# A change to a kernel

A Trainium2 kernel in Tile. Each change is traced through the code before it is run; then its result is given, and at the end why.

## The inputs

From the reference program:

~~~python
D_MODEL = 1024
BATCH = 1
SEQ = 1024
DEPTH = 1
N_META = 16
D_MIX = D_MODEL
EPS = 1e-6
DIFF_HEADS = 4
DIFF_QK_DIM = 64
DIFF_V_DIM = 2 * DIFF_QK_DIM
DIFF_WIDTH = DIFF_HEADS * DIFF_V_DIM
ATTN_BLOCK = 128
REL_BUCKETS = 32
REL_MAX_DIST = 128
HGRN_HEADS = 4
HGRN_EXPAND = 128
HGRN_WIDTH = D_MIX - DIFF_WIDTH
HGRN_HEAD_V = HGRN_WIDTH // HGRN_HEADS
HGRN_KDIM = HGRN_HEADS * HGRN_EXPAND
HGRN_CHUNK = 16
COL_SIZES = [DIFF_HEADS * 2 * DIFF_QK_DIM,
             DIFF_HEADS * 2 * DIFF_QK_DIM,
             DIFF_WIDTH,
             HGRN_KDIM,
             HGRN_KDIM,
             HGRN_WIDTH,
             HGRN_WIDTH]
IN_COLS = sum(COL_SIZES)
SPLITS = [int(s) for s in np.cumsum(COL_SIZES)[:-1]]
D_FF = 2816
CONV_WIDTH = 3
kernel_name = "hymba_diffattn_hgrn2_convffn_layer"
_drawn_inputs = setup_inputs
def setup_inputs(seed: int = 0) -> dict:
    key = jax.random.key(seed)
    ks = jax.random.split(key, 17)
    f32 = jnp.float32
    def nrm(k, shape, s):
        return jax.random.normal(k, shape, f32) * s
    def gain(k, shape):
        return 1.0 + 0.02 * jax.random.normal(k, shape, f32)
    return {
        "x": nrm(ks[0], (BATCH, SEQ, D_MODEL), 1.0),
        "meta_tokens": nrm(ks[1], (N_META, D_MODEL), 1.0),
        "rel_bias_table": nrm(ks[2], (REL_BUCKETS, DIFF_HEADS), 0.5),
        "hgrn_lb_logits": nrm(ks[3], (DEPTH + 1, HGRN_KDIM), 0.1),
        "ln_mix_pre": gain(ks[4], (DEPTH, D_MODEL)),
        "ln_mix_post": gain(ks[5], (DEPTH, D_MODEL)),
        "w_in": nrm(ks[6], (DEPTH, D_MODEL, IN_COLS), D_MODEL ** -0.5),
        "diff_lambda": nrm(ks[7], (DEPTH, 4, DIFF_QK_DIM), 0.1),
        "diff_subln": gain(ks[8], (DEPTH, DIFF_V_DIM)),
        "hgrn_gnorm": gain(ks[9], (DEPTH, HGRN_HEAD_V)),
        "w_out": nrm(ks[10], (DEPTH, D_MIX, D_MODEL), D_MIX ** -0.5),
        "ln_ffn_pre": gain(ks[11], (DEPTH, D_MODEL)),
        "ln_ffn_post": gain(ks[12], (DEPTH, D_MODEL)),
        "w_ffn_up": nrm(ks[13], (DEPTH, D_MODEL, 2 * D_FF), D_MODEL ** -0.5),
        "ffn_conv_w": nrm(ks[14], (DEPTH, CONV_WIDTH, 2 * D_FF), CONV_WIDTH ** -0.5),
        "ffn_conv_b": nrm(ks[15], (DEPTH, 2 * D_FF), 0.01),
        "w_ffn_down": nrm(ks[16], (DEPTH, D_FF, D_MODEL), D_FF ** -0.5),
    }
def setup_inputs(seed=0):
    import zlib
    import numpy as np
    out = dict(_drawn_inputs(seed))
    spreads = {}
    factors = {'ln_mix_post': 3.299,
     'diff_subln': 4.154,
     'hgrn_gnorm': 5.17,
     'ln_ffn_pre': 3.39,
     'ln_ffn_post': 4.999,
     'ffn_conv_b': 6.939}
    for name, (base, spread) in spreads.items():
        noise = np.random.default_rng([zlib.crc32(name.encode()), seed]).standard_normal(out[name].shape)
        drawn = base * np.exp(spread * noise) if base else spread * noise
        out[name] = __import__('jax').numpy.asarray(drawn.astype(out[name].dtype))
    for name, factor in factors.items():
        out[name] = (out[name] * factor).astype(out[name].dtype)
    return out
~~~

## The kernel

This version passes the check below. Parts that the changes do not touch are left out, as marked.

~~~python
import math
from contextlib import ExitStack, nullcontext
import concourse.bass as bass
import concourse.tile as tile
from concourse import mybir
from concourse._compat import with_exitstack
from concourse.masks import make_identity
F32 = mybir.dt.float32
F32R = mybir.dt.float32r
U8 = mybir.dt.uint8
AF = mybir.ActivationFunctionType
ALU = mybir.AluOpType
AX = mybir.AxisListType
PSUM = bass.MemoryType.PSUM
P = 128
META = 16
SEQ = 1024
L = META + SEQ
D = 1024
KD = D // P
DFF = 2816
NF = DFF // P
HEADS = 4
NBLK = 9
EPS = 1e-6
BIG = 9.0e18
NEG = -3.0e38
GROUPS = [(0, 3), (3, 6), (6, 9)]
WN = [258, 256]
C0 = [0, 514]
FA, FH, FO = 840, 800, 740
WR = 4
def start(i):
    return 0 if i == 0 else META + P * (i - 1)
def rows(i):
    return META if i == 0 else P
def place(t):
    return t + (0 if t < start(3) else 16)
class Ordered:
    def __init__(self, tc, engine, state):
        self.tc, self.engine, self.state = tc, engine, state
    def __getattr__(self, name):
        call = getattr(self.engine, name)
        def issue(*args, **kw):
            ins = call(*args, **kw)
            return self.tc.keep_in_program_order(ins) if self.state["ordered"] else ins
        return issue
def interleave(dense, sides, fill, lead=0):
    sides = list(sides)
    live = True
    def feed(budget):
        nonlocal live
        while live and budget > 0:
            c = next(dense, False)
            if c is False:
                live = False
            elif c is None:
                return
            else:
                budget -= c
    feed(lead)
    while sides:
        for s in list(sides):
            c = next(s, False)
            if c is False:
                sides.remove(s)
                continue
            feed(fill * (c or 1))
    feed(1e12)
@with_exitstack
def layer_kernel(ctx: ExitStack, tc: tile.TileContext, x, meta, xt, table, lbl, gpre, gpost, win,
# ... lines 72 to 74 left out
    V, A = Ordered(tc, nc.vector, state), Ordered(tc, nc.scalar, state)
    G = Ordered(tc, nc.gpsimd, state)
    T, SY = nc.tensor, nc.sync
    def pool(name, bufs, side="left", space=None):
        kw = {"side": side} if space is None else {"space": space}
        cm = tc.tile_pool(name=name, bufs=bufs, reuse_waits="tile", **kw)
        return cm, cm.__enter__()
    def close(*cms):
        for cm in cms:
            cm.__exit__(None, None, None)
# ... lines 85 to 91 left out
    def const(shape, name, dt=F32):
        return cp.tile(shape, dt, tag=name, name=name)
    ident = const([P, P], "ident")
# ... lines 95 to 110 left out
    hsc = dp.tile([SEQ, D], F32, tag="hsc", name="hsc")
    gsc = dp.tile([DFF, SEQ], F32, tag="gsc", name="gsc")
    tsc = dp.tile([4, DFF // 2, 512], F32, tag="tsc", name="tsc")
    msc = dp.tile([NBLK, P, 2, KD * P], F32, tag="msc", name="msc")
    rsc = dp.tile([HEADS, P * 384], F32, tag="rsc", name="rsc")
    def ps_in(name):
        return pp.tile([P, 512], F32, tag="ip", name=name, bufs=deep["ip"])
    def ps_m(name):
        return pp.tile([P, 512], F32, tag="m", name=name, bufs=deep["m"])
    def ps_s(name):
        return pp.tile([P, 2, 512], F32, tag="S", name=name)
    def split(hi, lo, raw, eng=None, after=None):
        A.copy(hi, raw)
        with nullcontext() if after is None else tc.issue_after(after.ins):
            low = (eng or G).tensor_tensor(lo, raw, hi.bitcast(F32), op=ALU.subtract)
        if eng in (None, G):
            lows.append(low)
        return low
    def load_split(src, name, where=None, bufs=4):
        raw = wp.tile([P, 512], F32, tag="wr", name=f"wr_{name}", bufs=WR)
        hi = (where or wp).tile([P, 512], F32R, tag="wh", name=f"wh_{name}", bufs=bufs)
        lo = (where or wp).tile([P, 512], F32R, tag="wl", name=f"wl_{name}", bufs=bufs)
        last_load.append(SY.dma_start(raw, src))
        split(hi, lo, raw)
        return hi, lo
    def rstd_of(dst, ss, n):
        A.activation(dst, ss, AF.Ln, bias=eps[: dst.shape[0]], scale=1.0 / n)
        return A.activation(dst, dst, AF.Exp, scale=-0.5)
    mx_cm, mxp = pool("mix", 1)
    MIX = {"X0": 2064, "X1": 2176, "X2": 2080}
    def mix_tile(tag, dt, name):
        return mxp.tile([P, MIX[tag]], dt, tag=tag, name=name)
    def gap(where, name, n):
        where.tile([P, n // 4], F32, tag=name, name=name, bufs=1)
    def long_tile(name):
        return mix_tile("X0", F32, name)
    def parts_tile(name):
        return mxp.tile([P, 2, 384], F32R, tag="ms", name=f"ms{name}", bufs=2)
    def parts_store(k, b0, b1, m, off):
        n = b1 - b0
        for l in range(2):
            SY.dma_start(msc[b0:b1, :, l, P * k:P * k + P].rearrange("b p c -> p b c"),
                         m[:, l, off:off + P * n].bitcast(F32).rearrange("p (b c) -> p b c", c=P))
    at_cm, atp = pool("at", 1)
    gap(atp, "edge", 64)
    ahi, alo = (atp.tile([P, KD, P * NBLK], F32R, tag=t, name=t) for t in ("ahi", "alo"))
    last_load, lows = [], []
    def down_sums():
        def quarter_of(k, r, c):
            kk = k + NF // 2 * r
            return wdown[P * kk: P * (kk + 1), 512 * c: 512 * (c + 1)]
        def add(j, k, src):
            with tc.issue_after(lows[-1].ins):
                G.dma_start(tsc[j][P * k: P * (k + 1)], src, accum_op=ALU.add, max_dma_last_dim=512)
        def copies(k):
            for j, r, c in ((0, 0, 1), (2, 1, 1), (1, 1, 1), (3, 1, 0)):
                with tc.issue_after(last_load[-1].ins):
                    SY.dma_start(tsc[j][P * k: P * (k + 1)], quarter_of(k, r, c))
        def firsts(k):
            add(0, k, quarter_of(k, 0, 0))
            add(2, k, quarter_of(k, 0, 1))
# ... lines 172 to 181 left out
    z_cm, zp = pool("pre", 2, "right")
    def load_m(m, name, where=None, bufs=4):
        return [load_split(win[m][:, 512 * c: 512 * (c + 1)], f"{name}_{c}", where, bufs) for c in range(2)]
    def proj_group(g, parts, name, evac):
        b0, b1 = GROUPS[g]
        t0, t1 = start(b0), start(b1 - 1) + P
        n = t1 - t0
        pt = ps_in(f"pi_{name}_{g}")
        for k in range(KD):
            yield from proj_step(pt[:, :n], parts, k, t0, t1, lambda: evac(g, b0, b1, t0, t1, pt[:, :n]))
    def proj_step(pt, parts, k, t0, t1, evac):
        cost = max(115.0, 0.42 * (t1 - t0))
        hi, lo = parts[k // 4]
# ... lines 195 to 204 left out
    gcol = zp.tile([P, KD], F32, tag="gcol", name="gcol", bufs=1)
    ones = zp.tile([P, P], F32, tag="ones", name="ones", bufs=1)
    G.memset(ones, 1.0)
    xr = []
    def open_xt(g):
        b0, b1 = GROUPS[g]
        w = KD * (start(b1 - 1) + P - start(b0))
        raw = mix_tile("X1", F32, "xr0") if g == 0 else zp.tile([P, w], F32, tag=f"xr{g}", name=f"xr{g}", bufs=1)
        xr.append(raw[:, :w].rearrange("p (k t) -> p k t", k=KD))
    def span(g):
        b0, b1 = GROUPS[g]
        return start(b0), start(b1 - 1) + P
    def load_xt(g, k0, k1):
        t0, t1 = span(g)
        SY.dma_start(xr[g][:, k0:k1], xt[:, KD * t0 + (t1 - t0) * k0:KD * t0 + (t1 - t0) * k1].rearrange("p (k t) -> p k t", k=k1 - k0))
    def cols(g):
        t0, t1 = span(g)
        return slice(place(t0), place(t0) + t1 - t0)
    def load_x(i):
        SY.dma_start(x_rows[i][: rows(i)], meta if i == 0 else x[P * (i - 1): P * i, :])
    def x_stat(i):
        r = rows(i)
        ss = zp.tile([P, 1], F32, tag="ss", name=f"ss{i}", bufs=3)
        A.activation(x_rows[i][:r], x_rows[i][:r], AF.Square, accum_out=ss[:r])
        rstd_of(ss[:r], ss[:r], D)
        dg = zp.tile([P, P], F32, tag="dg", name=f"dg{i}", bufs=3)
        A.mul(dg[:r, :r], ident[:r, :r], ss[:r])
        return dg
    def x_spread(g, stats):
        pt = ps_m(f"prs{g}")
        o = 0
        for i in range(*GROUPS[g]):
            r = rows(i)
            T.matmul(pt[:, o:o + r], ones[:r], stats[i][:r, :r], start=True, stop=True)
            o += r
        return pt[:, :o]
    def x_norm(g, k, pt):
        V.scalar_tensor_tensor(xr[g][:, k], xr[g][:, k], gcol[:, k:k + 1], pt, ALU.mult, ALU.mult)
    def x_hi(g, k):
        A.copy(ahi[:, k, cols(g)], xr[g][:, k])
    def x_lo(g, k, eng):
        return eng.tensor_tensor(alo[:, k, cols(g)], xr[g][:, k], ahi[:, k, cols(g)].bitcast(F32), op=ALU.subtract)
    def smalls():
        lg = zp.tile([P, 2, HEADS], F32, tag="lg", name="lg", bufs=1)
        SY.dma_start(lg, lbl)
        SY.dma_start(sub8, subln)
        V.tensor_scalar(sub8, sub8, 0.8, None, ALU.mult)
        SY.dma_start(gn, gnorm)
        SY.dma_start(cwt, cw)
        SY.dma_start(cbt, cb)
        lmx = zp.tile([P, HEADS], F32, tag="lmx", name="lmx", bufs=1)
        V.tensor_tensor(lmx, lg[:, 0], lg[:, 1], op=ALU.max)
        for l in range(2):
            V.tensor_tensor(lg[:, l], lg[:, l], lmx, op=ALU.subtract)
        A.activation(lg, lg, AF.Exp)
        V.tensor_tensor(lmx, lg[:, 0], lg[:, 1], op=ALU.add)
        V.reciprocal(lmx, lmx)
        V.tensor_tensor(lb, lg[:, 0], lmx, op=ALU.mult)
        V.tensor_scalar(omlb, lb, -1.0, 1.0, ALU.mult, ALU.add)
        V.tensor_scalar(nomlb, lb, -1.0, None, ALU.add)
    def lam_terms():
        lv = zp.tile([P, 4, 64], F32, tag="lv", name="lv", bufs=1)
        SY.dma_start(lv, lamv.to_broadcast([P, 256]))
        le = zp.tile([P, 2], F32, tag="le", name="le", bufs=1)
        for l in range(2):
            V.tensor_tensor(lv[:, 2 * l], lv[:, 2 * l], lv[:, 2 * l + 1], op=ALU.mult)
            V.reduce_sum(le[:, l:l + 1], lv[:, 2 * l], axis=AX.X)
        A.activation(le, le, AF.Exp)
        V.tensor_tensor(nlam, le[:, 1:2], le[:, 0:1], op=ALU.subtract)
        V.tensor_scalar(nlam, nlam, -(0.8 - 0.6 * math.exp(0.0)), None, ALU.add)
    def bias_tables():
        oh = zp.tile([64, 384], F32R, tag="oh", name="oh", bufs=1)
        raw = zp.tile([P, 384], F32, tag="rb", name="ohr", bufs=1)[:64]
        tb = zp.tile([64, HEADS], F32, tag="tb", name="tb", bufs=1)
        for l in range(2):
            SY.dma_start(raw[32 * l:32 * l + 32], onehot)
            SY.dma_start(tb[32 * l:32 * l + 32], table)
        tbb = zp.tile([64, HEADS, P], F32R, tag="tbb", name="tbb", bufs=1)
        A.copy(oh, raw)
        tbr = tb.rearrange("b (h o) -> b h o", o=1)
        V.tensor_copy(tbb, tbr.to_broadcast([64, HEADS, P]))
        V.tensor_tensor(tbb[32:], tbr[32:].to_broadcast([32, HEADS, P]), tbb[32:].bitcast(F32), op=ALU.subtract)
        for h in range(HEADS):
            pt = ps_m(f"pb{h}")
            T.matmul(pt[:, :384], tbb[:, h], oh, start=True, stop=True)
            rb = zp.tile([P, 384], F32, tag="rb", name=f"rb{h}", bufs=1)
            V.tensor_copy(rb, pt[:, :384])
            V.tensor_scalar(rb[:, :256], rb[:, :256], rb[:, 0:1], None, ALU.subtract)
            G.memset(rb[:, 256:], NEG)
            SY.dma_start(rsc[h].rearrange("(p c) -> p c", p=P), rb)
            yield
    def to_nat(dst, srcT, b0, b1, name):
        pt = ps_m(f"pn_{name}")
        j0 = max(b0, 1)
        off = start(j0) - start(b0)
        n = b1 - j0
        if b0 == 0:
            T.transpose(pt[:, 256:384], srcT[:, :P], ident)
        for j in range(n):
            T.transpose(pt[:, P * j: P * (j + 1)], srcT[:, off + P * j: off + P * (j + 1)], ident)
        if b0 == 0:
            A.copy(dst[:META, 0], pt[:META, 256:384])
        A.copy(dst[:, j0:b1], pt[:, : P * n].rearrange("p (j c) -> p j c", c=P))
    def sigmoid(dst, e, src):
        A.activation(e, src, AF.Exp, scale=-1.0)
        V.tensor_scalar(e, e, BIG, None, ALU.min)
        A.activation(e, e, AF.Ln, bias=one)
        A.activation(dst, e, AF.Exp, scale=-1.0)
# ... lines 313 to 316 left out
    def carried():
        tails = list(carry)
        carry.clear()
        return tails
    def hgrn_in(h):
        t = {
            "f": hp.tile([P, L], F32, tag="f", name=f"f{h}"),
            "kr": hp.tile([P, L], F32, tag="kr", name=f"kr{h}"),
            "vn": hp.tile([P, NBLK, P], F32, tag="vn", name=f"vn{h}"),
# ... lines 326 to 329 left out
        def ev_f(g, b0, b1, t0, t1, pt):
            fs = t["f"][:, t0:t1]
            sigmoid(fs, t["kr"][:, t0:t1], pt)
            A.activation(t["kr"][:, t0:t1], fs, AF.Identity, bias=omlb[:, h:h + 1], scale=nomlb[:, h:h + 1])
            A.activation(fs, fs, AF.Identity, bias=lb[:, h:h + 1], scale=omlb[:, h:h + 1])
        def ev_q(g, b0, b1, t0, t1, pt):
            A.mul(t["q"][:, t0:t1], pt, 128 ** -0.5)
        def ev_i(g, b0, b1, t0, t1, pt):
            ht = hp.tile([P, 384], F32, tag="ht", name=f"ht{h}_{g}", bufs=3)
            A.copy(ht[:, : t1 - t0], pt)
            late.append((t["vn"], ht, b0, b1, f"vh{h}_{g}"))
        def ev_g(g, b0, b1, t0, t1, pt):
            if g == 0:
                t["gate"] = hp.tile([P, L], F32, tag="gate", name=f"gate{h}")
            s = hp.tile([P, 384], F32, tag="sg", name=f"sg{h}_{g}")[:, : t1 - t0]
            sigmoid(s, s, pt)
            V.tensor_tensor(t["gate"][:, t0:t1], pt, s, op=ALU.mult)
        return t, [(16 + h, f"hf{h}", ev_f), (12 + h, f"hq{h}", ev_q), (20 + h, f"hi{h}", ev_i), (24 + h, f"hg{h}", ev_g)]
    def flush():
        while late:
            to_nat(*late.pop(0))
    def hgrn_head(t, done=None):
        h, f, kr, vn = t["h"], t["f"], t["kr"], t["vn"]
        big = range(1, NBLK)
        t1 = hp.tile([P, L // 2], F32, tag="tt", name=f"tt{h}")
        t2 = hp.tile([P, 384], F32, tag="ht", name=f"t2{h}", bufs=3)[:, : L // 4]
        tree = [f, t1, t2]
        a32 = hp.tile([P, 384], F32, tag="sg", name=f"a32{h}")[:, :256].rearrange("p (n c) -> p n c", n=8)
        def q(t0, t1_):
            return t["q"][:, t0:t1_]
        def halve(src, dst):
            pr = src.rearrange("p (b two) -> p b two", two=2)
            halved[0] = G.tensor_tensor(dst, pr[:, :, 0], pr[:, :, 1], op=ALU.mult)
        halve(f, t1)
        halve(t1, t2)
        def diag():
            pt = ps_m(f"pd{h}")
            for b in big:
                for g in range(4):
                    r0 = start(b) + 32 * g
                    T.matmul(pt[32 * g:32 * g + 32, 32 * (b - 1):32 * b], kr[:, r0:r0 + 32], q(r0, r0 + 32), start=True, stop=True)
            T.matmul(pt[:META, 256:272], kr[:, :META], q(0, META), start=True, stop=True)
            V.tensor_tensor(q(0, L), q(0, L), f, op=ALU.mult)
            V.tensor_tensor(a32, pt[:, :256].rearrange("p (n c) -> p n c", n=8),
                            ident32.rearrange("p (o c) -> p o c", o=1).to_broadcast([P, 8, 32]), op=ALU.mult)
            V.tensor_tensor(am[:META, 8, :META], pt[:META, 256:272], ident32[:META, :META], op=ALU.mult)
# ... lines 376 to 433 left out
        def chain(g):
# ... lines 435 to 437 left out
            kn = hp.tile([P, 3, P], F32, tag="ht", name=f"kn{nm}", bufs=3)
# ... lines 439 to 447 left out
            for c in range(nn):
                b = b0 + c
                ns = hp.tile([P, P], F32, tag="st", name=f"st{nm}_{c}", bufs=5)
# ... lines 451 to 484 left out
    def norm_tiles(nm):
        return (hp.tile([P, 3, P], F32, tag="on", name=f"on{nm}", bufs=2),
                hp.tile([P, 8], F32, tag="nss", name=f"nss{nm}", bufs=2))
    def normed(k, b0, src, on, ss, C, n, gain, nm, raw=None, gate=None):
# ... lines 489 to 496 left out
        pt = ps_m(f"ss{nm}")
        W = start(b0 + n - 1) + rows(b0 + n - 1) - start(b0)
# ... lines 499 to 504 left out
        else:
            V.scalar_tensor_tensor(raw, pt[:, :W], gain, gate, ALU.mult, ALU.mult)
        def halves(hi, lo, cols):
            A.copy(hi, raw[:, cols])
            V.tensor_tensor(lo, raw[:, cols], hi.bitcast(F32), op=ALU.subtract)
# ... lines 510 to 519 left out
    kl = [ap_.tile([P, L], F32R, tag=f"kl{m}", name=f"kl{m}") for m in range(2)]
    for m in range(2):
        G.memset(kl[m][64 * (1 - m): 64 * (2 - m)].bitcast(F32), 0.0)
    az = [ap_.tile([P, P], F32, tag=f"az{m}", name=f"az{m}") for m in range(2)]
    def attn_in(h):
        qs = [ap_.tile([P, L], F32R, tag=f"q{m}", name=f"q{m}_{h}") for m in range(2)]
        ks = [ap_.tile([P, L], F32R, tag=f"k{m}", name=f"k{m}_{h}") for m in range(2)]
        vn = ap_.tile([P, NBLK, P], F32, tag="avn", name=f"avn{h}")
        G.memset(vn[:, 0], 0.0)
        rr = ap_.tile([P, 256], F32, tag="rr", name=f"rr{h}")
        own = [slice(0, 64), slice(64, 128)]
        oth = [slice(64, 128), slice(0, 64)]
        def ev_q(g, b0, b1, t0, t1, pt):
            for m in range(2):
                A.mul(qs[m][own[m], t0:t1], pt[own[m]], 0.125)
            for m in range(2):
                V.scalar_tensor_tensor(qs[m][oth[m], t0:t1], pt[own[m]], 0.125, qs[m][own[m], t0:t1].bitcast(F32), ALU.mult, ALU.subtract)
        def ev_k(g, b0, b1, t0, t1, pt):
            for m in range(2):
                A.copy(ks[m][own[m], t0:t1], pt[own[m]])
            for m in range(2):
                V.tensor_tensor(kl[m][own[m], t0:t1], pt[own[m]], ks[m][own[m], t0:t1].bitcast(F32), op=ALU.subtract)
            for m in range(2):
                A.copy(ks[m][oth[m], t0:t1], ks[m][own[m], t0:t1].bitcast(F32))
        def ev_v(g, b0, b1, t0, t1, pt):
            vt = ap_.tile([P, 384], F32, tag="vt", name=f"vt{h}_{g}", bufs=1)
            A.copy(vt[:, : t1 - t0], pt)
            late.append((vn, vt, b0, b1, f"va{h}_{g}"))
        return (qs, ks, vn, rr), [(h, f"dq{h}", ev_q), (4 + h, f"dk{h}", ev_k), (8 + h, f"dv{h}", ev_v)]
    def attn(h, tens):
# ... lines 550 to 552 left out
        def scores(i):
            r = rows(i)
            q0 = start(i)
            W = q0 + r
            nm = f"{h}_{i}"
            pb = ap_.tile([P, 2, L], F32, tag="pb", name=f"pb{nm}", bufs=2)
            st = ap_.tile([P, 12], F32, tag="st", name=f"ast{nm}", bufs=3)
# ... lines 560 to 562 left out
            def qk_mm(dst, m, c0, n):
                T.matmul(dst, qs[m][:, q0:q0 + P], ks[m][:, c0:c0 + n], start=True, stop=False)
                T.matmul(dst, qs[m][:, q0:q0 + P], kl[m][:, c0:c0 + n], start=False, stop=True)
            nmx, sm, rc = st[:r, 0:2], st[:r, 2:4], st[:r, 4:5]
            if W <= 512:
                S = ps_s(f"S{nm}")
# ... lines 569 to 575 left out
            else:
                for m in range(2):
                    S = ps_s(f"S{nm}_{m}")
# ... lines 579 to 587 left out
                    else:
                        E = ps_s(f"E{nm}_{m}")[:, 0]
# ... lines 590 to 605 left out
        def values(i):
            r = rows(i)
            q0 = start(i)
            W = q0 + r
# ... lines 610 to 613 left out
            for pi, blks in enumerate(pieces):
                pt = ps_m(f"pt{nm}_{pi}")
                at = ap_.tile([P, len(blks) if pi == 2 else 4, P], F32, tag=f"at{pi // 2}", name=f"at{nm}_{pi}", bufs=2 - pi // 2)
# ... lines 617 to 629 left out
        def apply(i):
            r = rows(i)
            q0 = start(i)
            W = q0 + r
# ... lines 634 to 670 left out
        carry.append(pend.pop("tail"))
    def dense(tiles, preload=None, side=iter(())):
        parts = preload
        for idx, (m, name, evac) in enumerate(tiles):
# ... lines 675 to 678 left out
            for g in range(3):
                for step, c in enumerate(proj_group(g, parts, name, evac)):
                    if step == (8 if idx or g else 14):
                        flush()
                    yield c
            parts = nxt
    t_a, tiles = attn_in(0)
    third = [ap_.tile([P, 4, 512], F32R, tag="pb", name=f"w3{c}", bufs=2) for c in range(2)]
    slots = [t[:, D * n:D * n + D] for t in (mix_tile("X0", F32, "x0"), mix_tile("X2", F32, "x2")) for n in range(2)]
    x_rows = {0: zp.tile([P, KD * 3 * P], F32, tag="xr2", name="xm", bufs=1)[:, :D]}
    for i in range(1, NBLK):
        x_rows[i] = slots[(i - 1) % 4]
    raws, parts = {}, [[None, None] for _ in range(3)]
    def load_raw(j, c):
        if j == 2:
            raws[j, c] = zp.tile([P, 512], F32, tag=f"wv{c}", name=f"wv{c}", bufs=1)
        else:
            raws[j, c] = wp.tile([P, 512], F32, tag="wr", name=f"wr_{tiles[j][1]}_{c}", bufs=WR)
        SY.dma_start(raws[j, c], win[tiles[j][0]][:, 512 * c: 512 * (c + 1)])
    for i in (1, 2, 0):
        load_x(i)
    SY.dma_start(gcol, gpre)
    open_xt(0)
    open_xt(1)
    for c in range(2):
        load_xt(0, 4 * c, 4 * c + 4)
        for j in range(2):
            load_raw(j, c)
    for i in (3, 4):
        load_x(i)
    for c in range(2):
        load_raw(2, c)
    for c in range(2):
        load_xt(1, 4 * c, 4 * c + 4)
    for c in range(2):
        for j in range(3):
            if j < 2:
                parts[j][c] = tuple(wp.tile([P, 512], F32R, tag=t, name=f"{t}_{tiles[j][1]}_{c}", bufs=4) for t in ("wh", "wl"))
            else:
                parts[j][c] = third[c][:, 0], third[c][:, 1]
    def w_hi(j, c, eng):
        (eng.copy if eng is A else eng.tensor_copy)(parts[j][c][0], raws[j, c])
    def w_lo(j, c, eng):
        eng.tensor_tensor(parts[j][c][1], raws[j, c], parts[j][c][0].bitcast(F32), op=ALU.subtract)
    class Kinds:
        def __init__(self, j, g, bank):
            self.j, self.g = j, g
            self.t0, self.t1 = span(g)
            self.cs = cols(g)
            self.pt = bank(f"pi_{tiles[j][1]}_{g}")[:, : self.t1 - self.t0]
            self.n = 0
        def mm(self, k, w, a):
            T.matmul(self.pt, parts[self.j][k // 4][w][:, P * (k % 4): P * (k % 4 + 1)], a[:, k, self.cs],
                     start=(self.n == 0), stop=(self.n == 3 * KD - 1))
            self.n += 1
        def part(self, half, w, a):
            for k in range(4 * half, 4 * half + 4):
                self.mm(k, w, a)
        def out(self):
            tiles[self.j][2](self.g, *GROUPS[self.g], self.t0, self.t1, self.pt)
    state["ordered"] = True
    stats = {i: x_stat(i) for i in (1, 2, 0)}
    spread = {0: x_spread(0, stats)}
    for i in (5, 6):
        load_x(i)
    open_xt(2)
    for c in range(2):
        load_xt(2, 4 * c, 4 * c + 4)
    w_hi(0, 0, G)
    w_hi(1, 0, G)
    w_lo(0, 0, G)
    w_lo(1, 0, G)
    for k in range(KD):
        x_norm(0, k, spread[0])
        x_hi(0, k)
        if k == 5:
            for j in range(2):
                w_hi(j, 1, A)
    w_lo(0, 1, G)
    w_lo(1, 1, G)
    for c in range(2):
        w_hi(2, c, A)
    for k in range(KD):
        x_lo(0, k, V)
    for c in range(2):
        w_lo(2, c, G)
    for i in (3, 4, 5):
        stats[i] = x_stat(i)
    for i in (7, 8):
        load_x(i)
    dq, dk, dv = first = [Kinds(j, 0, ps_in) for j in range(3)]
    for half in range(2):
        for k in range(4 * half, 4 * half + 4):
            for kd in (dq, dk):
                kd.mm(k, 0, ahi)
    for half in range(2):
        for kd in (dq, dk):
            kd.part(half, 1, ahi)
    for half in range(2):
        dv.part(half, 0, ahi)
    for kd in (dq, dk):
        for half in range(2):
            kd.part(half, 0, alo)
    for half in range(2):
        dv.part(half, 1, ahi)
    for half in range(2):
        dv.part(half, 0, alo)
    spread[1] = x_spread(1, stats)
    for k in range(KD):
        x_norm(1, k, spread[1])
        x_hi(1, k)
        x_lo(1, k, G)
    for kd in first:
        kd.out()
    for m in range(2):
        G.memset(az[m], 0.0)
    for i in (6, 7, 8):
        stats[i] = x_stat(i)
    second = [Kinds(j, 1, ps_m) for j in range(3)]
    for k in range(KD):
        for kd in second:
            kd.mm(k, 0, ahi)
            kd.mm(k, 1, ahi)
    flush()
    smalls()
    lam_terms()
    tables = bias_tables()
    next(tables)
    for j, kd in enumerate(second):
        for half in range(2):
            kd.part(half, 0, alo)
        if j == 0:
            spread[2] = x_spread(2, stats)
    for k in range(KD):
        x_norm(2, k, spread[2])
        x_hi(2, k)
    for kd in second:
        kd.out()
    for k in range(KD):
        last_lo = x_lo(2, k, V)
    dq = Kinds(0, 2, ps_in)
    for w, a in ((0, ahi), (1, ahi), (0, alo)):
        for half in range(2):
            dq.part(half, w, a)
    dq.out()
    flush()
    state["ordered"] = False
    def head0():
        for j, (m, name, evac) in enumerate(tiles):
            if j:
                yield from proj_group(2, parts[j], name, evac)
    interleave(head0(), [tables], 2600)
# ... lines 831 to 834 left out
    mask = hp.tile([P, 5, 16], U8, tag="mask", name="mask")
    SY.dma_start(mask, masks)
    ident32 = hp.tile([P, 32], F32, tag="ident32", name="ident32")
    V.tensor_reduce(ident32, ident.rearrange("p (g j) -> p j g", g=4), axis=AX.X, op=ALU.add)
    am = hp.tile([P, NBLK, P], F32, tag="am", name="am")
# ... lines 840 to 852 left out
    y0 = yp.tile([P, NBLK, 512], F32, tag="y0", name="y0")
    ssy = yp.tile([P, NBLK, 4], F32, tag="ssy", name="ssy")
    gpo0 = yp.tile([P, 512], F32, tag="gpo0", name="gpo0")
    wo_low = {}
    def load_wo(n):
        res = []
        for k in range(KD):
            raw = wp.tile([P, 512], F32, tag="wr", name=f"wor{n}_{k}", bufs=WR)
            last_load.append(SY.dma_start(raw, wout[P * k: P * (k + 1), 512 * n: 512 * (n + 1)]))
            if n == 0 and k < 2:
                hi = wp.tile([P, 512], F32R, tag="wh", name=f"woh{n}_{k}", bufs=4)
                lo = wp.tile([P, 512], F32R, tag="wl", name=f"wol{n}_{k}", bufs=4)
            elif k < 5 if n == 0 else k > 5:
                hi, lo = (wsp.tile([P, 512], F32R, tag="wd", name=f"wo{x}{n}_{k}") for x in "hl")
            else:
                hi = wop.tile([P, 512], F32R, tag="woh", name=f"woh{n}_{k}")
                lo = wop.tile([P, 512], F32R, tag="wol", name=f"wol{n}_{k}")
# ... lines 870 to 876 left out
    def tok(i):
        return (2, 14) if i == 0 else (P, start(i))
    def out_part(m, py, wo, ks, first, last):
        r = m.shape[-1]
        for k in ks:
            hi, lo = wo[k]
            mh, ml = m[:, 0, k], m[:, 1, k]
            T.matmul(py[:r], mh, hi, start=(first and k == ks[0]), stop=False)
            yield 216
            T.matmul(py[:r], mh, lo, start=False, stop=False)
            yield 216
            T.matmul(py[:r], ml, hi, start=False, stop=(last and k == ks[-1]))
            yield 216
    def meta_part(py, wo, full):
        for k in range(KD - 1):
            hi, lo = wo[k]
            both = [(34, hi), (2, lo)]
            if k == KD - 2:
                both.reverse()
            for i, (r, w) in enumerate(both):
                T.matmul(py[:r], m0[:, 2 * k:2 * k + r], w, start=(k == 0 and i == 0), stop=(r == 34 and k == KD - 2))
                yield 216
            if k == 0 and full:
                yield from out_part(m0_7, py, wo[KD - 1:], range(1), False, False)
    SLOTS = (("X1", "X2", "mp", "X1", "X2", "mp", "X1", "X2"), ("mp", "X1", "X2", "mp", "X1", "X2", "mp", "X1"))
    def block_tile(n, i):
        tag = SLOTS[n][i - 1]
        if tag == "mp":
            return mlp.tile([P, 2, KD, P], F32R, tag="mp", name=f"mp{n}_{i}")
        return mix_tile(tag, F32R, f"mp{n}_{i}")[:, : 2 * KD * P].rearrange("p (l k t) -> p l k t", l=2, k=KD)
    def block_load(m, i, k0, k1):
        return SY.dma_start(m[:, :, k0:k1].bitcast(F32).rearrange("p l k t -> p l (k t)"), msc[i][:, :, P * k0:P * k1])
    def first_load(i):
        blocks[i] = block_tile(0, i)
        block_load(blocks[i], i, 0, 4)
        loaded[i] = block_load(blocks[i], i, 4, 7)
    def second_load(i):
        blocks[i] = block_tile(1, i)
        block_load(blocks[i], i, 0, 4)
        block_load(blocks[i], i, 4, 7 if i == 1 else 8)
# ... lines 917 to 921 left out
    def y0_gain(p):
        r = tok(p)[0]
        return G.tensor_tensor(y0[:r, p], y0[:r, p], gpo0[:r], op=ALU.mult)
    def out_last(p):
        r = tok(p)[0]
        py = ps_b(f"pz{p}")
        m = m0_7 if p == 0 else k7(p)
        for _ in out_part(m, py, wo0[KD - 1:], range(1), True, True):
            pass
        V.tensor_tensor(y0[:r, p], y0[:r, p], py[:r], op=ALU.add)
        junk = qp.tile([P, 512], F32, tag="junk", name=f"jz{p}", bufs=1)
        A.activation(junk[:r], y0[:r, p], AF.Square, accum_out=ssy[:r, p, 0:1])
        A.activation(ssy[:r, p, 0:1], ssy[:r, p, 0:1], AF.Identity, bias=eps[:r], scale=1.0 / D)
        if p < 3:
            y0_gain(p)
    def out_first():
        pys = {}
        steps = [(1, 0), (2, 0), (1, 1), (2, 1), (1, 2), (2, 2)] + [(i, c) for i in range(3, NBLK) for c in range(3)]
        KS = (range(0, 2), range(2, 4), range(4, 7))
        for i, c in steps:
# ... lines 942 to 950 left out
            if i == 4 and c == 2:
                py = ps_in("py0_0")
                yield from meta_part(py, wo0, False)
                part = ap_.tile([P, L], F32, tag="q0", name="part")[:2, :512]
# ... lines 955 to 960 left out
    def ps_b(name):
        return pp.tile([P, 512], F32, tag="b", name=name)
# ... lines 963 to 966 left out
    for p in (1, 0):
        a_cm, a2p = pool(f"a2_{p}", 1, "right")
        a_cms.append(a_cm)
        at2.append(a2p.tile([P, KD, 2 * WN[p]], F32, tag=f"at2_{p}", name=f"at2_{p}"))
# ... lines 971 to 973 left out
    def load_raw4(ft):
        raws.clear()
        for nm, m, c in (("11", ft, 0), ("22", ft + NF, 1), ("21", ft + NF, 0), ("12", ft, 1)):
            raws[nm] = swp.tile([P, 512], F32, tag="ra", name=f"ra{ft}_{nm}", bufs=5)
            with tc.issue_after(loaded[4].ins):
                SY.dma_start(raws[nm], wup[m][:, 512 * c: 512 * (c + 1)])
    def w_sum(nm, a, b, op):
        sums[nm] = wp.tile([P, 512], F32, tag="wr", name=f"ws{nm}", bufs=WR)
        G.tensor_tensor(sums[nm], a, b, op=op)
        return sums[nm]
    def prep(q):
# ... lines 985 to 1004 left out
        hi = where.tile([P, 512], F32R, tag="wh", name=f"uh{q}", bufs=4)
        lo = where.tile([P, 512], F32R, tag="wl", name=f"ul{q}", bufs=4)
# ... lines 1007 to 1009 left out
    def prep_plain():
        load_raw4(0)
        for j, nm in enumerate(("11", "12", "21", "22")):
            where = swp if j % 2 else wp
            hi = where.tile([P, 512], F32R, tag="wh", name=f"uh{nm}", bufs=4)
            lo = where.tile([P, 512], F32R, tag="wl", name=f"ul{nm}", bufs=4)
            split(hi, lo, raws[nm], G, halved[0])
            plain[nm] = (hi, lo)
    prep_plain()
    wo = load_wo(1)
    xh0 = ep.tile([P, 2 * D], F32, tag="e0", name="xh0")
    gap(ep, "gap5", 192)
    m7 = ep.tile([P, 8 * WN[0]], F32R, tag="e1", name="m7")[:, 16:].rearrange("p (b l t) -> p b l t", b=8, l=2)
# ... lines 1023 to 1027 left out
    gfb = qp.tile([P, D], F32, tag="gfb", name="gfb", bufs=1)
# ... lines 1029 to 1031 left out
    def load_xh(i):
        r = tok(i)[0]
        if i:
            xhs[i] = qp.tile([P, D], F32, tag="xh", name=f"xh{i}")
        else:
            xhs[i], xhs["sum"] = xh0[:, :D], xh0[:, D:]
        SY.dma_start(xhs[i][:r], meta[14:16, :] if i == 0 else x[P * (i - 1): P * i, :])
    def post(i, py, free=None):
# ... lines 1040 to 1045 left out
        else:
            a2 = bp.tile([P, D], F32, tag="a2", name=f"a2_{i}", bufs=1)
        tmp = qp.tile([P, 512], F32, tag="tmp", name=f"tmp{i}", bufs=1)
        junk = qp.tile([P, 512], F32, tag="junk", name=f"junk{i}", bufs=1)
# ... lines 1050 to 1052 left out
        A.activation(s1, s1, AF.Ln, bias=ssy[:r, i, 0:1], scale=1.0 / D)
        A.activation(s1, s1, AF.Exp, scale=-0.5)
# ... lines 1055 to 1072 left out
        for half in range(2):
# ... lines 1074 to 1085 left out
    def t_tiles(p, j, where, tag):
        tag, n, off = (tag + (8 * WN[p], 0)[len(tag) - 1:])[:3]
        both = where.tile([P, n], F32R, tag=tag, name=f"t{p}_{j}")[:, off:off + 8 * WN[p]].rearrange("p (a c) -> p a c", a=8)
        return both[:, 0:4], both[:, 4:8]
    def t_split(p, j, src, where, *tag):
        hi, lo = t_tiles(p, j, where, tag)
        marks["cast"] = A.copy(hi, src)
        marks["low"] = V.tensor_tensor(lo, src, hi.bitcast(F32), op=ALU.subtract)
        tt[p][j] = (hi, lo)
    def quarter(p, j):
        n = WN[p]
        a, c = {0: (0, 0), 7: (0, n), 4: (4, 0), 6: (4, n)}[j]
        return at2[p][:, a:a + 4, c:c + n]
# ... lines 1099 to 1103 left out
        V.tensor_tensor(b12, b22, b12, op=ALU.subtract)
        V.tensor_tensor(b22, b22, b11, op=ALU.subtract)
# ... lines 1106 to 1111 left out
        V.tensor_tensor(b21, b21, b22, op=ALU.subtract)
# ... lines 1113 to 1115 left out
    def run(*args):
        for _ in out_part(*args):
            pass
    def k7(i):
        return m7[:, i - 1:i].rearrange("p b l t -> p l b t")
    for i in range(1, NBLK):
        py = ps_b(f"py1_{i}")
# ... lines 1123 to 1172 left out
    def outputs(ft, p):
        if ft == 1 or ft and ft % 2 == NF % 2:
            if p == 0:
                return [dn.tile([P, 2 * WN[0]], F32, tag="gk", name=f"{t}{ft}_{p}") for t in ("ug", "uu")]
            return [dn.tile([P, 512], F32R, tag=g, name=f"{t}{ft}_{p}").bitcast(F32) for g, t in (("gh", "ug"), ("gl", "uu"))]
        return [xup.tile([P, 2 * WN[0]], F32, tag=t, name=f"{t}{ft}_{p}") for t in ("ug", "uu")]
    def conv(ft, p, side, u):
        m = ft + NF * side
        w = 2 * WN[p] - 2
        c = cv.tile([P, 514], F32, tag=f"c{side}", name=f"c{side}_{ft}_{p}", bufs=2 if side else 3)[:, :w]
        A.activation(c, u[:, 2:2 + w], AF.Identity, bias=cbt[:, m:m + 1], scale=cwt[:, m, 2:3])
        V.scalar_tensor_tensor(c, u[:, 1:1 + w], cwt[:, m, 1:2], c, ALU.mult, ALU.add)
        V.scalar_tensor_tensor(c, u[:, 0:w], cwt[:, m, 0:1], c, ALU.mult, ALU.add)
        return c
    def gated(ft, p, ug, uu):
        cg = conv(ft, p, 0, ug)
        A.activation(cg, cg, AF.Gelu_apprx_tanh)
        cu = conv(ft, p, 1, uu)
        marks["mult"] = G.tensor_tensor(cg, cg, cu, op=ALU.mult)
        marks["store"] = SY.dma_start(gsc[P * ft: P * (ft + 1), C0[p]:C0[p] + 2 * WN[p] - 2], cg)
# ... lines 1193 to 1209 left out
    def unit(ft, p, bank):
# ... lines 1211 to 1215 left out
        pair = mxp.tile([P, 768], F32, tag="ms", name=f"xu_{nm}", bufs=2)
        x1, u2 = pair[:, :n], pair[:, WN[0]:WN[0] + n]
        u3 = xup.tile([P, WN[0]], F32, tag="u3", name=f"u3_{nm}")[:, :n]
        def mm(j, pt, first):
            hi, lo = made[7 * ft + j]
            th, tl = tt[p][j]
            for k in range(4):
                s = slice(P * k, P * (k + 1))
                T.matmul(pt, hi[:, s], th[:, k], start=(first and k == 0), stop=False, skip_group_check=True)
                T.matmul(pt, hi[:, s], tl[:, k], start=False, stop=False, skip_group_check=True)
                T.matmul(pt, lo[:, s], th[:, k], start=False, stop=(k == 3), skip_group_check=True)
# ... lines 1227 to 1230 left out
        pb = bank(f"pb{nm}")[:, :n]
# ... lines 1232 to 1238 left out
        V.tensor_tensor(u3, pb, x1, op=ALU.add)
# ... lines 1240 to 1286 left out
    NH = NF // 2
    LOOK = 3
    ORDER = (1, 2, 5, 6, 3, 7, 4)
    keep, ready = {}, {}
    def g_src(k, half):
        return gsc[P * k: P * (k + 1), 512 * half: 512 * (half + 1)]
    def g_in(k, half, nm):
        t = dn.tile([P, 2 * WN[0]], F32, tag="gk", name=f"gi{nm}_{k}")[:, :512]
        SY.dma_start(t, g_src(k, half))
        return t
    def w_in(pr, k):
        t = swp.tile([P, 512], F32, tag="ra", name=f"wi{pr}_{k}", bufs=5)
        if pr in (5, 6, 7, 4):
            SY.dma_start(t, tsc[(5, 6, 7, 4).index(pr)][P * k: P * (k + 1)])
        else:
            kk, half = {1: (k, 0), 2: (k + NH, 0), 3: (k + NH, 1)}[pr]
            SY.dma_start(t, wdown[P * kk: P * (kk + 1), 512 * half: 512 * (half + 1)])
        return t
    def operands(pr, k, loaded=None):
# ... lines 1306 to 1326 left out
        gh = dn.tile([P, 512], F32R, tag="gh", name=f"gh{nm}")
        gl = dn.tile([P, 512], F32R, tag="gl", name=f"gl{nm}")
        split(gh, gl, a, V)
        wh = wp.tile([P, 512], F32R, tag="wh", name=f"wh{nm}", bufs=4)
        wl = wp.tile([P, 512], F32R, tag="wl", name=f"wl{nm}", bufs=4)
# ... lines 1332 to 1354 left out
    TAIL = 4
    keep.update({nm: fp.tile([P, NH, 512], F32, tag=nm, name=nm) for nm in ("ga", "gb", "gc", "gs")})
    c11 = fp.tile([P, 4, 512], F32, tag="c11", name="c11")
    x5 = fp.tile([P, 4, 512], F32, tag="x5", name="x5")
    gfo = fp.tile([P, D], F32, tag="gfo", name="gfo")
    ssd = fp.tile([P, 8, 2], F32, tag="ssd", name="ssd")
    x1 = ep.tile([P, 4, 512], F32, tag="e0", name="x1")
    u2 = ep.tile([P, 4, 512], F32, tag="e1", name="u2")
    SY.dma_start(gfo, gfpost.to_broadcast([P, D]))
    def sums5(k):
        SY.dma_start(keep["gc"][:, k], g_src(k, 1))
        b = g_in(k + NH, 1, "5")
        V.tensor_tensor(keep["gs"][:, k], b, keep["gc"][:, k], op=ALU.subtract)
        SY.dma_start(keep["ga"][:, k], g_src(k, 0))
# ... lines 1369 to 1372 left out
    def ahead(i):
        if i < len(steps):
            ready[i] = operands(*steps[i])
        for k in early.get(i, []):
            sums5(k)
    banks = {}
    def mms(i, m, cs=slice(0, 512)):
        pr, k = steps[i]
        gh, gl, wh, wl = ready[i]
        s = slice(P * m, P * (m + 1))
        py, wh, wl = banks[pr][m][:, cs], wh[:, cs], wl[:, cs]
        T.matmul(py, gh[:, s], wh, start=(k == 0 and pr not in (3, 7)), stop=False, skip_group_check=True)
        T.matmul(py, gh[:, s], wl, start=False, stop=False, skip_group_check=True)
        T.matmul(py, gl[:, s], wh, start=False, stop=(k == NH - 1), skip_group_check=True)
    hhs = {}
    def squares(src, m, c):
        sq = wp.tile([P, 512], F32, tag="wr", name=f"sq{m}_{c}", bufs=WR)
        A.activation(sq, src, AF.Square, accum_out=ssd[:, m, c:c + 1])
    def rstd(m, c):
        s_ = ssd[:, m, c:c + 1]
        A.activation(s_, s_, AF.Ln, bias=ssd[:, m, 1 - c:2 - c], scale=1.0 / D)
        A.activation(s_, s_, AF.Exp, scale=-0.5)
        return s_
    def as_bias(m, c):
        s_ = ssd[:, m, c:c + 1]
        A.activation(s_, s_, AF.Identity, bias=eps, scale=1.0 / D)
    def evac(pr, m, py):
# ... lines 1400 to 1410 left out
        elif pr == 3:
# ... lines 1412 to 1415 left out
            hh = fp.tile([P, D], F32, tag="hh", name=f"hh{m}", bufs=2)
# ... lines 1417 to 1439 left out
    def last_rows():
        parts = slice(0, 256), slice(256, 512)
        part = ssd[:, 0, 0:1]
        s_ = ssd[:, 7, 0:1]
        for q, cs in enumerate(parts):
# ... lines 1445 to 1448 left out
            sq = wp.tile([P, 512], F32, tag="wr", name=f"sq7_{2 + q}", bufs=WR)
# ... lines 1450 to 1462 left out
    for i, (pr, k) in enumerate(steps):
        ahead(i + LOOK)
        if k == 0:
# ... lines 1466 to 1468 left out
            if pr == 4:
                hh4 = fp.tile([P, 4, D], F32, tag="gs", name="hh4")
# ... lines 1471 to 1485 left out
_NAMES = ["x", "meta", "xt", "table", "lbl", "gpre", "gpost", "win", "lamv", "subln", "gnorm", "wout",
# ... lines 1487 to 1489 left out
    def c(a):
        return np.ascontiguousarray(a)
# ... lines 1492 to 1528 left out
def kernel(**inputs):
# ... lines 1530 to 1535 left out
    for name in _NAMES:
        a = arrays[name]
        feed[f"in_{name}_dram"] = a
        args.append(nc.dram_tensor(f"in_{name}_dram", a.shape, mybir.dt.from_np(a.dtype), kind="ExternalInput").ap())
    args.append(nc.dram_tensor("out_0_dram", (SEQ, D), F32, kind="ExternalOutput").ap())
# ... lines 1541 to 1545 left out
~~~

## The check

Each version is built for the chip and then run in the instruction-level simulator with its race detector on. The run must end, and the outputs must be finite and agree with the reference within bounds. A version can fail by a data race, a semaphore race, a deadlock, NaN or inf, wrong values, a read of memory that it has not written, or a refusal by the build. The simulator fills memory that was never written with NaN and refuses most reads of bytes that still belong to an earlier tile. Tile gives a tile its slot at its first write; tiles of one tag take their slots in the order in which the code first writes them, while other ready work may be reordered; a deadlock over slots is found when the kernel is built.

## Change 1, to the kernel above

~~~diff
--- before.py
+++ after.py
@@ -222,14 +222,25 @@
         return slice(place(t0), place(t0) + t1 - t0)
     def load_x(i):
         SY.dma_start(x_rows[i][: rows(i)], meta if i == 0 else x[P * (i - 1): P * i, :])
-    def x_stat(i):
-        r = rows(i)
-        ss = zp.tile([P, 1], F32, tag="ss", name=f"ss{i}", bufs=3)
-        A.activation(x_rows[i][:r], x_rows[i][:r], AF.Square, accum_out=ss[:r])
-        rstd_of(ss[:r], ss[:r], D)
-        dg = zp.tile([P, P], F32, tag="dg", name=f"dg{i}", bufs=3)
-        A.mul(dg[:r, :r], ident[:r, :r], ss[:r])
-        return dg
+    def x_stats(g, on_vector=()):
+        blks = range(*GROUPS[g])
+        ss = zp.tile([P, 3], F32, tag="ss", name=f"ss{g}", bufs=3)
+        if g == 0:
+            V.memset(ss, 1.0)
+        for c, i in sorted(enumerate(blks), key=lambda b: b[1] == 0):
+            r = rows(i)
+            if i in on_vector:
+                V.tensor_tensor(x_rows[i][:r], x_rows[i][:r], x_rows[i][:r], op=ALU.mult)
+                V.reduce_sum(ss[:r, c:c + 1], x_rows[i][:r], axis=AX.X)
+            else:
+                A.activation(x_rows[i][:r], x_rows[i][:r], AF.Square, accum_out=ss[:r, c:c + 1])
+        rstd_of(ss, ss, D)
+        res = {}
+        for c, i in enumerate(blks):
+            r = rows(i)
+            res[i] = zp.tile([P, P], F32, tag="dg", name=f"dg{i}", bufs=3)
+            V.tensor_scalar(res[i][:r, :r], ident[:r, :r], ss[:r, c:c + 1], None, ALU.mult)
+        return res
     def x_spread(g, stats):
         pt = ps_m(f"prs{g}")
         o = 0
@@ -272,27 +283,29 @@
         A.activation(le, le, AF.Exp)
         V.tensor_tensor(nlam, le[:, 1:2], le[:, 0:1], op=ALU.subtract)
         V.tensor_scalar(nlam, nlam, -(0.8 - 0.6 * math.exp(0.0)), None, ALU.add)
-    def bias_tables():
+    def bias_loads():
         oh = zp.tile([64, 384], F32R, tag="oh", name="oh", bufs=1)
         raw = zp.tile([P, 384], F32, tag="rb", name="ohr", bufs=1)[:64]
         tb = zp.tile([64, HEADS], F32, tag="tb", name="tb", bufs=1)
         for l in range(2):
             SY.dma_start(raw[32 * l:32 * l + 32], onehot)
             SY.dma_start(tb[32 * l:32 * l + 32], table)
+        return oh, raw, tb
+    def bias_casts(oh, raw, tb):
         tbb = zp.tile([64, HEADS, P], F32R, tag="tbb", name="tbb", bufs=1)
         A.copy(oh, raw)
         tbr = tb.rearrange("b (h o) -> b h o", o=1)
         V.tensor_copy(tbb, tbr.to_broadcast([64, HEADS, P]))
         V.tensor_tensor(tbb[32:], tbr[32:].to_broadcast([32, HEADS, P]), tbb[32:].bitcast(F32), op=ALU.subtract)
-        for h in range(HEADS):
-            pt = ps_m(f"pb{h}")
-            T.matmul(pt[:, :384], tbb[:, h], oh, start=True, stop=True)
-            rb = zp.tile([P, 384], F32, tag="rb", name=f"rb{h}", bufs=1)
-            V.tensor_copy(rb, pt[:, :384])
-            V.tensor_scalar(rb[:, :256], rb[:, :256], rb[:, 0:1], None, ALU.subtract)
-            G.memset(rb[:, 256:], NEG)
-            SY.dma_start(rsc[h].rearrange("(p c) -> p c", p=P), rb)
-            yield
+        return tbb, oh
+    def bias_table(h, tbb, oh):
+        pt = ps_m(f"pb{h}")
+        T.matmul(pt[:, :384], tbb[:, h], oh, start=True, stop=True)
+        rb = zp.tile([P, 512], F32, tag=f"wv{h}", name=f"rb{h}", bufs=1)[:, :384] if h < 2 else zp.tile([P, 384], F32, tag="rb", name=f"rb{h}", bufs=1)
+        V.tensor_copy(rb, pt[:, :384])
+        V.tensor_scalar(rb[:, :256], rb[:, :256], rb[:, 0:1], None, ALU.subtract)
+        V.memset(rb[:, 256:], NEG)
+        SY.dma_start(rsc[h].rearrange("(p c) -> p c", p=P), rb)
     def to_nat(dst, srcT, b0, b1, name):
         pt = ps_m(f"pn_{name}")
         j0 = max(b0, 1)
@@ -685,9 +698,10 @@
     t_a, tiles = attn_in(0)
     third = [ap_.tile([P, 4, 512], F32R, tag="pb", name=f"w3{c}", bufs=2) for c in range(2)]
     slots = [t[:, D * n:D * n + D] for t in (mix_tile("X0", F32, "x0"), mix_tile("X2", F32, "x2")) for n in range(2)]
-    x_rows = {0: zp.tile([P, KD * 3 * P], F32, tag="xr2", name="xm", bufs=1)[:, :D]}
-    for i in range(1, NBLK):
-        x_rows[i] = slots[(i - 1) % 4]
+    spare = zp.tile([P, KD * 3 * P], F32, tag="xr2", name="xm", bufs=1)
+    x_rows = {0: spare[:, :D], 5: spare[:, D:2 * D]}
+    for n, i in enumerate((1, 2, 3, 4, 6, 7, 8)):
+        x_rows[i] = slots[n % 4]
     raws, parts = {}, [[None, None] for _ in range(3)]
     def load_raw(j, c):
         if j == 2:
@@ -697,17 +711,18 @@
         SY.dma_start(raws[j, c], win[tiles[j][0]][:, 512 * c: 512 * (c + 1)])
     for i in (1, 2, 0):
         load_x(i)
-    SY.dma_start(gcol, gpre)
     open_xt(0)
     open_xt(1)
-    for c in range(2):
-        load_xt(0, 4 * c, 4 * c + 4)
-        for j in range(2):
-            load_raw(j, c)
-    for i in (3, 4):
+    load_raw(0, 0)
+    load_xt(0, 0, 4)
+    SY.dma_start(gcol, gpre)
+    load_raw(1, 0)
+    load_xt(0, 4, 8)
+    for j, c in ((0, 1), (1, 1), (2, 0), (2, 1)):
+        load_raw(j, c)
+    for i in (3, 4, 5):
         load_x(i)
-    for c in range(2):
-        load_raw(2, c)
+    bias = bias_loads()
     for c in range(2):
         load_xt(1, 4 * c, 4 * c + 4)
     for c in range(2):
@@ -737,23 +752,21 @@
         def out(self):
             tiles[self.j][2](self.g, *GROUPS[self.g], self.t0, self.t1, self.pt)
     state["ordered"] = True
-    stats = {i: x_stat(i) for i in (1, 2, 0)}
+    stats = x_stats(0, (0,))
     spread = {0: x_spread(0, stats)}
-    for i in (5, 6):
+    for i in (6, 7):
         load_x(i)
-    open_xt(2)
-    for c in range(2):
-        load_xt(2, 4 * c, 4 * c + 4)
     w_hi(0, 0, G)
+    w_lo(0, 0, G)
     w_hi(1, 0, G)
-    w_lo(0, 0, G)
     w_lo(1, 0, G)
     for k in range(KD):
         x_norm(0, k, spread[0])
         x_hi(0, k)
+        if k == 3:
+            w_hi(0, 1, A)
         if k == 5:
-            for j in range(2):
-                w_hi(j, 1, A)
+            w_hi(1, 1, A)
     w_lo(0, 1, G)
     w_lo(1, 1, G)
     for c in range(2):
@@ -762,18 +775,22 @@
         x_lo(0, k, V)
     for c in range(2):
         w_lo(2, c, G)
-    for i in (3, 4, 5):
-        stats[i] = x_stat(i)
-    for i in (7, 8):
-        load_x(i)
+    tbb = bias_casts(*bias)
+    stats = x_stats(1)
+    open_xt(2)
+    for c in range(2):
+        load_xt(2, 4 * c, 4 * c + 4)
+    load_x(8)
     dq, dk, dv = first = [Kinds(j, 0, ps_in) for j in range(3)]
-    for half in range(2):
-        for k in range(4 * half, 4 * half + 4):
-            for kd in (dq, dk):
-                kd.mm(k, 0, ahi)
-    for half in range(2):
+    for k in range(4):
         for kd in (dq, dk):
-            kd.part(half, 1, ahi)
+            kd.mm(k, 0, ahi)
+            kd.mm(k, 1, ahi)
+    for k in range(4, KD):
+        for kd in (dq, dk):
+            kd.mm(k, 0, ahi)
+    for kd in (dq, dk):
+        kd.part(1, 1, ahi)
     for half in range(2):
         dv.part(half, 0, ahi)
     for kd in (dq, dk):
@@ -788,46 +805,46 @@
         x_norm(1, k, spread[1])
         x_hi(1, k)
         x_lo(1, k, G)
+    stats = x_stats(2)
     for kd in first:
         kd.out()
-    for m in range(2):
-        G.memset(az[m], 0.0)
-    for i in (6, 7, 8):
-        stats[i] = x_stat(i)
     second = [Kinds(j, 1, ps_m) for j in range(3)]
     for k in range(KD):
         for kd in second:
             kd.mm(k, 0, ahi)
             kd.mm(k, 1, ahi)
-    flush()
-    smalls()
-    lam_terms()
-    tables = bias_tables()
-    next(tables)
-    for j, kd in enumerate(second):
-        for half in range(2):
-            kd.part(half, 0, alo)
-        if j == 0:
-            spread[2] = x_spread(2, stats)
+    for h in range(2):
+        bias_table(h, *tbb)
+    spread[2] = x_spread(2, stats)
     for k in range(KD):
         x_norm(2, k, spread[2])
         x_hi(2, k)
+        last_lo = x_lo(2, k, G)
+    flush()
     for kd in second:
+        for half in range(2):
+            kd.part(half, 0, alo)
         kd.out()
+    dq, dk, dv = [Kinds(j, 2, ps_in) for j in range(3)]
     for k in range(KD):
-        last_lo = x_lo(2, k, V)
-    dq = Kinds(0, 2, ps_in)
+        for kd in (dq, dk):
+            kd.mm(k, 0, ahi)
+            kd.mm(k, 1, ahi)
+    for h in range(2, HEADS):
+        bias_table(h, *tbb)
+    flush()
+    for kd in (dq, dk):
+        for half in range(2):
+            kd.part(half, 0, alo)
+        kd.out()
     for w, a in ((0, ahi), (1, ahi), (0, alo)):
         for half in range(2):
-            dq.part(half, w, a)
-    dq.out()
-    flush()
+            dv.part(half, w, a)
+    dv.out()
     state["ordered"] = False
-    def head0():
-        for j, (m, name, evac) in enumerate(tiles):
-            if j:
-                yield from proj_group(2, parts[j], name, evac)
-    interleave(head0(), [tables], 2600)
+    with tc.issue_after(last_lo.ins):
+        smalls()
+        lam_terms()
     close(z_cm, p_cm)
     p_cm, pp = pool("ps", 2, space=PSUM)
     deep.update(ip=2, m=2)
~~~

### Trace

1. The hunks in order, as touches only.
 - `x_stat(i)` becomes `x_stats(g, on_vector)`: tag `ss` goes from [P,1] to [P,3], three `dg` tiles are made per call, and the scaling by `ss` moves to V.
 - `bias_tables` is split into `bias_loads`, `bias_casts` and `bias_table(h)`; rb0 and rb1 use tags `wv0`/`wv1`, rb2 and rb3 use `rb`, and the NEG memset moves from G to V.
 - `x_rows`: block 5 moves into the second part of `spare` (tag `xr2`); 1, 2, 3, 4, 6, 7, 8 rotate over four slots.
 - Load order on SY changes, and `bias_loads` comes early.
 - Stats, casts and loads are reordered; `open_xt(2)` moves after `x_stats(1)`.
 - Matmul order inside `Kinds` changes.
 - The last hunk removes `G.memset(az[m], 0.0)`, moves `x_stats(2)`, the tables, `flush`, `smalls` and `lam_terms`, replaces `head0` by three `Kinds` of group 2, and moves `x_lo(2, k)` to G.

2. `x_stats(0, (0,))`: does anything read unwritten `ss`? `V.memset(ss, 1.0)` fills 128x3. The sort key puts blocks 1 and 2 first, written by `accum_out=ss[:r, c:c + 1]` for c = 1, 2. Block 0 follows with r = 16, by `V.reduce_sum` into c = 0. Rows 16 to 127 of column 0 keep 1.0, so `rstd_of(ss, ss, D)` sees finite data. Groups 1 and 2 have r = 128 for all three columns. Closed by the memset.

3. Are the right `dg` tiles consumed? `stats` is now replaced per group. `x_spread(0, stats)` precedes `x_stats(1)`; `x_spread(1, stats)` precedes `x_stats(2)`; `x_spread(2, stats)` follows it. The three slots of `dg` for group 1 wait on three matmuls that depend only on group 0. No circular wait. V's `tensor_scalar` takes an fp32 [P,1] scalar, which the Trainium skill's Vector engine page allows.

4. Row slots: 1→0, 2→1, 3→2, 4→3, 6→0, 7→1, 8→2. `load_x(6)` and `load_x(7)` follow the reads of blocks 1 and 2; `load_x(8)` follows the read of block 3 in `x_stats(1)`. Block 5 occupies columns 1024 to 2047 of the 3072-wide `spare`. Could `xr2` overwrite it early? `open_xt(2)` and its loads come after `x_stats(1)`, and the new tile of `xr2` (bufs=1) gets its slot after the last access to `xm`, all of which is issued earlier. Closed.

5. Bias buffers. `raw` (tag `rb`) is read by `A.copy(oh, raw)` in `bias_casts`, before rb2 is written. rb0 uses `wv0`, whose earlier tile `raws[2, 0]` is last read by `w_lo(2, 0, G)`, issued earlier. rb3 waits for the store of rb2, whose producers precede it on V. `rb[:, :256]` and `rb[:, 256:]` cover all 384 columns. Closed.

6. Accumulation counts in `Kinds`. dq of group 0: k = 0..3 twice is 8, k = 4..7 once is 4, `part(1, 1, ahi)` is 4, then 8 for alo: 24 = 3*KD, so start falls on n = 0 and stop on n = 23. dv has 8+8+8. Group 2's dq and dk have 16+8, and dv 24. Each sum contains every product once.

7. PSUM slots of tag `m`: prs0, prs1, three second banks, pb0, pb1, prs2, then the flush bank, then pb2, pb3 and the second flush's bank. The three second banks are held until their `out()`, after x_norm(2). The initial `deep["m"]` is on a left-out line. The old code also opened prs2 while all three second banks were held, so at least four slots exist; with four, one rotates through pb0, pb1, prs2 and pn, each freed by V or A work that comes earlier in program order. For `ip`, `first` already held three at once, and group 2's three wait on `first`'s outs, issued earlier. No cycle follows.

8. `vt` has bufs=1. Group 0's `vt` is written by `first` dv's out and drained by the `flush()` before the second outs; group 1's is drained by the `flush()` before the last `dv.out()`. Group 2's stays in `late`, as it did when `head0` produced it. No slot waits on a later reader here.

9. `smalls()` and `lam_terms()` move later. Do earlier lines read `lb`, `omlb`, `nlam` or `sub8`? The group 0 to 2 evacuations are `attn_in`'s `ev_q`, `ev_k`, `ev_v`, which use none of them. The `zp` tiles used are still before `close(z_cm, p_cm)`. `issue_after(last_lo.ins)` concerns G now, and these functions trace only V, A and SY work; it cannot form a loop.

10. The removed block:
`for m in range(2): G.memset(az[m], 0.0)`.
Is the write moved elsewhere? The added lines hold two memsets, `V.memset(ss, 1.0)` and `V.memset(rb[:, 256:], NEG)`; neither names az. The allocation `az = [ap_.tile([P, P], F32, tag=f"az{m}", ...)]` stays, directly beside `kl`, whose memset of the unwritten half remains. So after the change no printed line writes `az[0]` or `az[1]`.

11. Who reads az? The body of `attn` with `values` and `apply` is left out in part, so the consuming line is not printed. What the printed lines show: az is one persistent [P,P] tile per m, zeroed once before any head, outside `attn_in(h)`. That is the shape of a zero-padded operand of which a head writes only a part, such as the 16 meta rows; `G.memset(vn[:, 0], 0.0)` in `attn_in` pads the value side of the same block to 128 rows. A zero on the other operand does not help, since NaN times zero is NaN. With the memset gone, whatever az relied on for its zeros is never written under that name.

12. Could another write cover it? `az` has its own tags, so no other tile of the printed code supplies its bytes. A full overwrite per head would make the original memset pointless; a left-out second memset is possible but nothing printed supports it.

13. Weighing. The reordered stats, slots, banks and bias tables close on their lines, so a deadlock or a race is not indicated. The lost zeroing of `az` is met on every schedule when attention first uses these tiles. The forecast is a read of never-written memory, which might alternatively be reported through the NaN fill.

Verdict before the run: it reads memory that it has not written, or goes out of bounds (chance of passing: 10 in 100).

### Result

The version read memory that it had not written, or went out of bounds.

~~~text
RuntimeError: Attempt to read data for sbuf tensor az0_116 (id: 25) accessed memory that's partially uninitialized
~~~

## Why change 1 failed

Another version passed the same check. Against the failing version:

~~~diff
--- before.py
+++ after.py
@@ -250,9 +250,9 @@
             o += r
         return pt[:, :o]
     def x_norm(g, k, pt):
-        V.scalar_tensor_tensor(xr[g][:, k], xr[g][:, k], gcol[:, k:k + 1], pt, ALU.mult, ALU.mult)
+        return V.scalar_tensor_tensor(xr[g][:, k], xr[g][:, k], gcol[:, k:k + 1], pt, ALU.mult, ALU.mult)
     def x_hi(g, k):
-        A.copy(ahi[:, k, cols(g)], xr[g][:, k])
+        return A.copy(ahi[:, k, cols(g)], xr[g][:, k])
     def x_lo(g, k, eng):
         return eng.tensor_tensor(alo[:, k, cols(g)], xr[g][:, k], ahi[:, k, cols(g)].bitcast(F32), op=ALU.subtract)
     def smalls():
@@ -775,6 +775,8 @@
         x_lo(0, k, V)
     for c in range(2):
         w_lo(2, c, G)
+    for m in range(2):
+        G.memset(az[m], 0.0)
     tbb = bias_casts(*bias)
     stats = x_stats(1)
     open_xt(2)
@@ -817,9 +819,9 @@
         bias_table(h, *tbb)
     spread[2] = x_spread(2, stats)
     for k in range(KD):
-        x_norm(2, k, spread[2])
-        x_hi(2, k)
-        last_lo = x_lo(2, k, G)
+        last_norm = x_norm(2, k, spread[2])
+        last_hi = x_hi(2, k)
+        x_lo(2, k, G)
     flush()
     for kd in second:
         for half in range(2):
@@ -842,7 +844,7 @@
             dv.part(half, w, a)
     dv.out()
     state["ordered"] = False
-    with tc.issue_after(last_lo.ins):
+    with tc.issue_after(last_norm.ins), tc.issue_after(last_hi.ins):
         smalls()
         lam_terms()
     close(z_cm, p_cm)
~~~

The change drops `for m in range(2): G.memset(az[m], 0.0)` from the block after `kd.out()` of `first`, while the allocation `az = [ap_.tile([P, P], F32, tag=f"az{m}", ...)]` stays. The two memsets the diff adds go to `ss` and to `rb[:, 256:]`, so no printed line writes `az[0]` or `az[1]` any more. The message names `az0_116` and says "partially uninitialized". So some bytes of the read were written and others were not. That fits a per-head partial write into a tile whose remainder relied on the memset. The reader and that partial write lie in left-out lines, so which rows they cover is not shown.

The deciding rule, that a read of never-written memory can fail the run, comes from the check and the message. In the earlier passing kernel the removed memset covered all 128x128 elements of both tiles before any head used them.

The repair puts the same two memsets back, after `w_lo(2, c, G)`. Its other lines only change the `issue_after` anchors from `last_lo` to `last_norm` and `last_hi`, and write nothing to `az`. That supplies the missing bytes, so it is a cure and does not merely silence the check.

On a chip the unwritten part would hold whatever was there before. Whether that reaches an output depends on the unprinted consumer. A chip run is not run.

The trace in hindsight. The forecast was right. Step 10 decided it: it listed the removed memset, searched the added memsets and found neither naming `az`. The recounts hold: the sums in step 6 give 24 = 3*KD for each bank it counts, the slots in step 4 match `n % 4`, and step 2's columns 1 and 2 are filled before column 0.

Steps 11 and 12 rested on left-out lines. The 16 meta rows were a guess, which the message neither confirms nor refutes. The word "partially" does support the partial write, and it settles step 12's doubts: neither a full overwrite nor a left-out second memset covers what is read. Step 7 left the initial `deep["m"]` unseen; the build finished, so no slot deadlock was found.

To carry over. When a reordering change deletes a one-time zeroing of a persistent tile, look for another write of that whole tile under that name before its first read. If the allocation remains and only partial writes are left that do not together cover what is read, the padding is unwritten.
